# A change to a kernel

A Trainium2 kernel in Tile. Each change is traced through the code before it is run; then its result is given, and at the end why.

## The inputs

From the reference program:

~~~python
D_MODEL = 1024
BATCH = 1
SEQ = 1024
DEPTH = 2
GRID_W = 64
CTX_LEN = 256
N_EVEN = (DEPTH + 1) // 2
N_ODD = DEPTH // 2
EPS = 1e-6
ROPE_THETA = 10000.0
Q_BLOCK = 128
MOD_STD = 0.5
D_RNN = D_MODEL // 2
LRU_BLOCKS = 8
LRU_BS = D_RNN // LRU_BLOCKS
LRU_CONV_W = 4
LRU_PAD = (1, 2)
RG_C = 8.0
LRU_A_MIN = 0.9
LRU_A_MAX = 0.999
MLA_HEADS = 8
MLA_NOPE = 64
MLA_ROPE = 32
MLA_V = (D_MODEL - D_RNN) // MLA_HEADS
MLA_Q_RANK = 3 * D_MODEL // 8
MLA_KV_RANK = D_MODEL // 4
IN_AB = 2 * D_RNN + MLA_Q_RANK + MLA_KV_RANK + MLA_ROPE
DIFF_HEADS = 8
DIFF_DH = D_MODEL // (2 * DIFF_HEADS)
IN_C = 3 * D_MODEL
D_FF = 2816
FFN_CONV_W = 3
FFN_PAD = (1, 1)
kernel_name = 'hybrid_rglru_mla_diffattn_convffn_dit'
~~~

The reference program's inputs, by name, type and shape:

~~~text
x: float32 [1, 1024, 1024]
c: float32 [1, 1024]
ctx: float32 [1, 256, 1024]
c_ctx: float32 [1024]
w_mod: float32 [2, 1024, 6144]
b_mod: float32 [2, 6144]
g_norm1: float32 [2, 1024]
g_norm2: float32 [2, 1024]
w_in_ab: float32 [1, 1024, 1696]
lru_conv_w: float32 [1, 4, 512]
lru_conv_b: float32 [1, 512]
lru_gate_w: float32 [1, 2, 2, 8, 64, 64]
lru_gate_b: float32 [1, 2, 2, 512]
lru_lambda: float32 [1, 2, 512]
mla_g_q: float32 [1, 384]
mla_g_kv: float32 [1, 256]
mla_w_uq: float32 [1, 384, 768]
mla_w_ukv: float32 [1, 256, 1024]
mla_gq_nope: float32 [1, 64]
mla_gk_nope: float32 [1, 64]
mla_gq_rope: float32 [1, 32]
mla_gk_rope: float32 [1, 32]
w_out_ab: float32 [1, 1024, 1024]
w_in_c: float32 [1, 1024, 3072]
diff_gq: float32 [1, 64]
diff_gk: float32 [1, 64]
diff_lam: float32 [1, 4, 64]
diff_g_out: float32 [1, 128]
w_out_c: float32 [1, 1024, 1024]
ffn_w_up: float32 [2, 1024, 5632]
ffn_conv_w: float32 [2, 3, 2816]
ffn_conv_b: float32 [2, 2816]
ffn_w_down: float32 [2, 2816, 1024]
~~~

## The kernel

This version passes the check below. Parts that the changes do not touch are left out, as marked.

~~~python
import math
from contextlib import ExitStack
import numpy as np
import concourse.bass as bass
import concourse.bacc as bacc
import concourse.tile as tile
from concourse import mybir
from concourse.masks import make_identity
from concourse.bass_utils import run_bass_kernel_spmd
F32 = mybir.dt.float32
F32R = mybir.dt.float32r
AF = mybir.ActivationFunctionType
ALU = mybir.AluOpType
AX = mybir.AxisListType
MUL, ADD, SUB = ALU.mult, ALU.add, ALU.subtract
P = 128
D = 1024
KT = D // P
SEQ, CTX = 1024, 256
NTX, NTC = SEQ // P, CTX // P
NT = NTX + NTC
TOK = SEQ + CTX
EPS = 1e-6
DFF = 2816
NF = DFF // P
# ... lines 26 to 30 left out
FRONT0 = "n n n n q n q n q n q n q n q n q n q n q q q"
FRONT1 = """i0 r0 i0 r0 r0 r0 r0 i1 r1 r0 i1 r1 r1 r1 r1 i2 r2 r1 i2 r2 r2 r2 r2 i3 r3 r2 i3 r3 r3 r3 r3
k k k k k k k k k k k r3"""
MODS = dict(f0="", f1="", f2="", f3="", e="p4 p5 p6 p7 p8 p9")
LAM_INIT = 0.8 - 0.6 * math.exp(-0.3)
COLS = {}
# ... lines 37 to 44 left out
NCOL = _n
class K:
    def __init__(self, tc, io):
        self.tc, self.nc, self.io = tc, tc.nc, io
    def sb(self, stack, name, **kw):
        return stack.enter_context(self.tc.tile_pool(name=name, bufs=1, reuse_waits="tile", **kw))
    def ps(self, stack, name):
        return self.sb(stack, name, space=bass.MemoryType.PSUM)
    def round_to(self, eng, out, x):
        nc = self.nc
        if eng == "p":
            nc.gpsimd.tensor_scalar(out, x, 1.0, 1.0, op0=MUL, op1=MUL)
        elif eng == "a":
            nc.scalar.copy(out, x)
        else:
            nc.vector.tensor_copy(out, x)
    def rest(self, eng, out, x, hi):
        e = self.nc.gpsimd if eng == "p" else self.nc.vector
        e.tensor_tensor(out, x, hi.bitcast(F32), op=SUB)
    def unit(self, src, pool=None, bufs=4, heng="p", leng="v"):
        n = src.shape[-1]
        size = 1024 if pool is None else n
        raw = self.W.tile([P, 1024], F32, tag="wr", bufs=3, name="wr")
        self.nc.sync.dma_start(raw[:, :n], src)
        pool = pool or self.W
        hi = pool.tile([P, size], F32R, tag="wh", bufs=bufs, name="wh")
        lo = pool.tile([P, size], F32R, tag="wl", bufs=bufs, name="wl")
        self.round_to(heng, hi[:, :n], raw[:, :n])
        self.rest(leng, lo[:, :n], raw[:, :n], hi[:, :n])
        return hi, lo
    def mm3(self, out, a, b, start, stop):
        mm = self.nc.tensor.matmul
        mm(out, a[0], b[0], start=start, stop=False)
        mm(out, a[1], b[0], start=False, stop=False)
        mm(out, a[0], b[1], start=False, stop=stop)
    def rstd(self, pool, ms, n, p=P, eng="p"):
        nc = self.nc
        y = pool.tile([P, 24], F32, tag="rs_y", bufs=4, name="rs_y")[:p, :n]
        t = pool.tile([P, 24], F32, tag="rs_t", bufs=4, name="rs_t")[:p, :n]
# ... lines 84 to 93 left out
    def col(self, name, i=0, n=1):
        o, w = COLS[name]
        assert i + n <= w
        return self.cols[:, o + i:o + i + n]
    def mod_chunk_pe(self, pool, l, ch):
        nc, io = self.nc, self.io
        ps = self.PS.tile([P, 2, 512], F32, tag="p2", bufs=4, name="modps")
        raws = dict(tag="wr", bufs=3, name="wr") if pool is self.W else dict(tag="mr", bufs=6, name="mr")
        brow = pool.tile([P, 1024], F32, **raws)[0:1, :512]
        nc.sync.dma_start(brow, io["b_mod"][l:l + 1, ch * 512:(ch + 1) * 512])
        for u in range(4):
            raw = pool.tile([P, 1024], F32, **raws)
# ... lines 106 to 110 left out
        rows = self.S.tile([2, 512], F32, tag="mrow", bufs=1, name="mrow")
# ... lines 112 to 121 left out
    def mod_chunk_dve(self, pool, l, ch, nctx):
        nc, io = self.nc, self.io
        if pool is self.W:
            both = pool.tile([P, 1024], F32, tag="wh", bufs=4, name="macc")
            acc = [both[:, c * 512:(c + 1) * 512] for c in range(2)]
        else:
            acc = [pool.tile([P, 512], F32, tag=f"macc{c}", bufs=1, name="macc") for c in range(nctx)]
# ... lines 129 to 131 left out
        for u in range(4):
            raw = self.W.tile([P, 1024], F32, tag="wr", bufs=3, name="wr")
# ... lines 134 to 139 left out
        ps = self.PS.tile([P, 2, 512], F32, tag="p2", bufs=4, name="modps")
        for c in range(nctx):
            if which in (2, 5):
                nc.tensor.matmul(ps[0:1, c, :], self.ones[:, 0:1], acc[c], start=True, stop=True)
                rows = self.S.tile([2, 512], F32, tag="mrow", bufs=1, name="mrow")
                nc.vector.tensor_copy(rows[0:1, :], ps[0:1, c, :])
                nc.sync.dma_start(self.garow[l, which // 3, c][:, (ch % 2) * 512:(ch % 2 + 1) * 512], rows[0:1, :])
            else:
# ... lines 148 to 150 left out
                nc.vector.tensor_copy(self.mcol[l][:, 4 * ch:4 * ch + 4, c], ps[:, c, 0:4])
    def run(self, work, order):
        for x in order.split():
            if x in work:
                next(work[x], None)
            else:
                self.mods0(x)
    def mods0(self, place):
        for x in MODS[place].split():
            if x[0] == "p":
                self.mod_chunk_pe(self.W, 0, int(x[1:]))
            else:
                self.mod_chunk_dve(self.W, 0, int(x[1:]), 2)
    def mod_finish(self, l, half, c):
        a = self.C.tile([P, 8], F32, tag=f"A{l}{half}{c}", name="A")
        b = self.C.tile([P, 8], F32, tag=f"B{l}{half}{c}", name="B")
        o = 24 * half
        self.nc.vector.scalar_tensor_tensor(a, self.mcol[l][:, o + 8:o + 16, c], 1.0,
                                            self.col("g1" if half == 0 else "g2", 8 * l, 8), op0=ADD, op1=MUL)
        self.nc.vector.tensor_copy(b, self.mcol[l][:, o:o + 8, c])
        return a, b
    def ga(self, pool, l, half, c, tag):
        t = pool.tile([P, D], F32, tag=tag, name="ga")
        self.nc.sync.dma_start(t, self.garow[l, half, c].to_broadcast([P, D]))
        return t
    def normV(self, pool, xt, AB, v, n=P, out=None):
        nc = self.nc
        A, B = AB
        xn = xt if out is None else out
        ps = self.PS.tile([P, 2, 512], F32, tag="p2", bufs=4, name="ntp")
        psv = ps.rearrange("p a (b c) -> p (a b) c", c=P)
        ss = pool.tile([P, 1], F32, tag="ss", bufs=4, name="ss")
# ... lines 183 to 193 left out
    def normT(self, pool, xt, AB, uh, ul, c0):
        v = pool.tile([P, KT, P], F32, tag="v", bufs=2, name="v")
        self.normV(pool, xt, AB, v)
        self.split(v, uh[:, :, c0:c0 + P], ul[:, :, c0:c0 + P])
    def split(self, x, hi, lo):
        self.nc.scalar.copy(hi, x)
        self.rest("v", lo, x, hi)
    def lru_prep(self):
        nc, S = self.nc, self.S
        lam = self.col("lam", 0, 8)
        def t(nm):
            return S.tile([P, 8], F32, tag="lp_" + nm, name=nm)
        ng, e, z, z2, s = t("ng"), t("e"), t("z"), t("z2"), t("s")
        nc.vector.tensor_scalar(ng, lam, -1.0, None, op0=MUL)
        nc.vector.tensor_tensor(e, lam, ng, op=ALU.min)
        nc.scalar.activation(e, e, AF.Exp)
        nc.vector.tensor_scalar(z, e, 2.0, None, op0=ADD)
        nc.vector.reciprocal(z, z)
        nc.vector.tensor_mul(z, z, e)
        nc.vector.tensor_mul(z2, z, z)
        n = 21
        nc.vector.memset(s, 1.0 / n)
        for k in range(n - 2, 0, -2):
            nc.vector.tensor_mul(s, s, z2)
            nc.vector.tensor_scalar(s, s, 1.0 / k, None, op0=ADD)
        nc.vector.tensor_mul(s, s, z)
        nc.vector.tensor_scalar(ng, ng, 0.0, None, op0=ALU.max)
        nc.vector.scalar_tensor_tensor(s, s, 2.0, ng, op0=MUL, op1=ADD)
        self.sp8 = self.C.tile([P, 8], F32, tag="sp8", name="sp8")
        self.sp4 = self.C.tile([P, 8], F32, tag="sp4", name="sp4")
        nc.vector.tensor_scalar(self.sp8, s, -8.0, None, op0=MUL)
        nc.vector.tensor_scalar(self.sp4, s, 4.0, None, op0=MUL)
    def lru(self, L, f, xg):
        nc = self.nc
        xr, gel = xg[f]
        xc = L.tile([P, TOK], F32, tag="xc", name="xc")
        nc.vector.tensor_scalar(xc, xr, self.col("lcw", 4 * f + 1), self.col("lcb", f), op0=MUL, op1=ADD)
        for tap, sh in ((0, -1), (2, 1), (3, 2)):
            for s, e in ((0, SEQ), (SEQ, TOK)):
                o0, o1 = (s - sh, e) if sh < 0 else (s, e - sh)
                nc.vector.scalar_tensor_tensor(xc[:, o0:o1], xr[:, o0 + sh:o1 + sh], self.col("lcw", 4 * f + tap),
                                               xc[:, o0:o1], op0=MUL, op1=ADD)
        xh = L.tile([P, TOK], F32R, tag="xh", name="xh")
        xl = L.tile([P, TOK], F32R, tag="xl", name="xl")
        self.round_to("p", xh, xc)
        self.rest("v", xl, xc, xh)
        gh, gl = self.unit(self.io["gate_w"][f], pool=L, bufs=1)
        G = {}
        for d in range(2):
            for g in range(2):
                out = G[d, g] = L.tile([P, TOK], F32, tag=f"gate{d}{g}", name="gate")
                gs = slice((2 * d + g) * P, (2 * d + g + 1) * P)
                w = (gh[:, gs], gl[:, gs])
                yield
                pa = self.PS.tile([P, 2, 512], F32, tag="p2", bufs=4, name="gpa")
                if g == 0:
                    pb = self.PS.tile([P, 2, 512], F32, tag="p2", bufs=4, name="gpb")
                for o, c0, n in ((pa[:, 0, :], 0, 512), (pa[:, 1, :], 512, 512), (pb[:, g, :256], 1024, 256)):
                    self.mm3(o, w, (xh[:, c0:c0 + n], xl[:, c0:c0 + n]), True, True)
                b = self.col("lgb", (2 * d + g) * 4 + f)
                nc.scalar.activation(out[:, 0:SEQ], pa.rearrange("p a b -> p (a b)"), AF.Sigmoid, bias=b)
                nc.scalar.activation(out[:, SEQ:TOK], pb[:, g, :256], AF.Sigmoid, bias=b)
            nc.gpsimd.tensor_tensor(out, out, xc, op=MUL)
        T = [L.tile([P, TOK], F32, tag=f"h{d}", name="t") for d in range(2)]
        for d in range(2):
            nc.scalar.activation(T[d], G[d, 0], AF.Tanh, scale=self.sp4[:, 4 * d + f:4 * d + f + 1])
        for d in range(2):
            nc.scalar.activation(G[d, 0], G[d, 0], AF.Exp, scale=self.sp8[:, 4 * d + f:4 * d + f + 1])
        for d in range(2):
            nc.scalar.activation(T[d], T[d], AF.Sqrt)
        yield
        for d in range(2):
            a, i, h = G[d, 0], G[d, 1], T[d]
            nc.vector.scalar_tensor_tensor(h, a, 1.0, h, op0=ADD, op1=MUL)
            nc.vector.tensor_mul(i, i, h)
            if d == 0:
                nc.vector.tensor_tensor_scan(h[:, SEQ:], a[:, SEQ:], i[:, SEQ:], 0.0, MUL, ADD)
                nc.vector.tensor_tensor_scan(h[:, :SEQ], a[:, :SEQ], i[:, :SEQ], h[:, TOK - 1:TOK], MUL, ADD)
            else:
                def rv(t, s, e):
                    return t[:, s:e][:, ::-1]
                nc.vector.tensor_tensor_scan(rv(h, SEQ, TOK), rv(a, SEQ, TOK), rv(i, SEQ, TOK), 0.0, MUL, ADD)
                nc.vector.tensor_tensor_scan(rv(h, 0, SEQ), rv(a, 0, SEQ), rv(i, 0, SEQ), h[:, SEQ:SEQ + 1], MUL, ADD)
        nc.vector.tensor_add(T[0], T[0], T[1])
        nc.vector.tensor_mul(T[0], T[0], gel)
        nc.sync.dma_start(self.y_d[f], T[0])
    def rope(self, pool, src, Ct, St, dst, H, half, eng):
        nc = self.nc
        w = 4 * half
        A = pool.tile([P, H, w], F32, tag="ropeA", bufs=2, name="ropeA")
        B = pool.tile([P, H, w], F32, tag="ropeB", bufs=2, name="ropeB")
        bc = [P, H, w]
        eng.tensor_tensor(A, src, Ct.unsqueeze(1).to_broadcast(bc), op=MUL)
        eng.tensor_tensor(B, src, St.unsqueeze(1).to_broadcast(bc), op=MUL)
        def halves(t, x):
            return t[:, :, x * 2 * half:(x + 1) * 2 * half].rearrange("p h (y n) -> p h y n", y=2)
        for x in range(2):
            eng.tensor_tensor(halves(dst, x), halves(A, x), halves(B, x)[:, :, ::-1, :], op=ADD)
    def evacT(self, hi, lo, ps, scale):
        nc = self.nc
        if scale is None:
            nc.scalar.copy(hi, ps)
            self.rest("v", lo, ps, hi)
        else:
            nc.scalar.activation(hi, ps, AF.Copy, scale=scale)
            nc.vector.scalar_tensor_tensor(lo, ps, scale, hi.bitcast(F32), op0=MUL, op1=SUB)
    def layer0_front(self):
        nc, io, tc = self.nc, self.io, self.tc
        with ExitStack() as st:
            with ExitStack() as st1:
                U = self.sb(st1, "u0")
                u = [[U.tile([P, KT, n], F32R, tag=f"u{x}{i}", name="u") for x in range(2)]
                     for i, n in enumerate((512, 512, 256))]
                def ut(t):
                    i, j = divmod(t, 4)
                    return [x[:, :, j * P:(j + 1) * P] for x in u[i]]
                with ExitStack() as st2:
                    F = self.sb(st2, "front0")
                    for ch in (2, 3, 0, 1):
                        self.mod_chunk_pe(F, 0, ch)
                    AB = [self.mod_finish(0, 0, c) for c in range(2)]
                    xs, vs = {}, {}
                    def load(t):
                        xs[t] = F.tile([P, D], F32, tag="x", bufs=4, name="x")
                        nc.scalar.dma_start(xs[t], self.h0(t))
                    def norm(t):
                        vs[t] = F.tile([P, KT, P], F32, tag="v", bufs=2, name="v")
                        self.normV(F, xs[t], AB[t >= NTX], vs[t])
                    norms = self.staggering(range(NT), (load, 0), (norm, 1), (lambda t: self.split(vs[t], *ut(t)), 2))
                    latents = self.latents(self.sb(st, "latents", side="right"), ut)
                    work = {"n": norms, "q": latents(0), "k": latents(1)}
                    self.run(work, FRONT0)
                self.lru_prep()
                L = self.sb(st, "lru", side="right")
                def proj(f):
                    w = self.unit(io["w_in_fm"][f])
                    pa = self.PS.tile([P, 2, 512], F32, tag="p2", bufs=4, name="xpa")
                    pb = self.PS.tile([P, 2, 512], F32, tag="p2", bufs=4, name="xpb")
                    for i, o in enumerate((pa[:, 0, :], pa[:, 1, :], pb[:, 0, :256])):
                        for k in range(KT):
                            self.mm3(o, [x[:, k * P:(k + 1) * P] for x in w],
                                     [x[:, k, :] for x in u[i]], k == 0, k == KT - 1)
                    return pa.rearrange("p a b -> p (a b)"), pb[:, 0, :256]
                xg = {}
                def inputs(f):
                    pa, pb = proj(f)
                    gel = L.tile([P, TOK], F32, tag="gel", bufs=2, name="gel")
                    xr = L.tile([P, TOK], F32, tag="xr", bufs=1, name="xr")
                    nc.scalar.copy(xr[:, :SEQ], pa)
                    nc.scalar.copy(xr[:, SEQ:], pb)
                    xg[f] = (xr, gel)
                    yield
                    pa, pb = proj(4 + f)
                    nc.scalar.activation(gel[:, :SEQ], pa, AF.Gelu_apprx_tanh)
                    nc.scalar.activation(gel[:, SEQ:], pb, AF.Gelu_apprx_tanh)
                for f in range(4):
                    work[f"i{f}"], work[f"r{f}"] = inputs(f), self.lru(L, f, xg)
                with tc.manual_schedule(engines={mybir.EngineType.Activation}):
                    self.run(work, FRONT1)
            self.mla_up()
            self.mods0("e")
    def latents(self, L, ut):
        nc, io = self.nc, self.io
        weights, pss = {}, {}
        parts = (("w_in_q", 384, 2, "gq", 0, 3), ("w_in_kv", 288, 3, "gkv", 3, 2))
        def product(item):
            j, t = item
            _, n, per, _, _, _ = parts[j]
            ps = pss[item] = self.PS.tile([P, 2, 512], F32, tag="p2", bufs=4, name="latp")
            for k in range(KT):
                o = (k % per) * n
                self.mm3(ps[:, 0, :n], [x[:, k, :] for x in ut(t)], [x[:, o:o + n] for x in weights[k // per]],
                         k == 0, k == KT - 1)
        def finish(item):
            j, t = item
            _, n, _, gain, k0, nk = parts[j]
            ps = pss.pop(item)
            xn = L.tile([P, 384], F32, tag="lxn", bufs=2, name="xn")
            ss = L.tile([P, 2], F32, tag="lss", bufs=4, name="ss")
            segs = [(0, nk * P)] + ([(nk * P, 32)] if j else [])
            for i, (c, w) in enumerate(segs):
                nc.scalar.activation(xn[:, c:c + w], ps[:, 0, c:c + w], AF.Square, scale=w ** -0.5,
                                     accum_out=ss[:, i:i + 1])
            m = len(segs)
            nc.vector.tensor_scalar(ss[:, :m], ss[:, :m], EPS, None, op0=ADD)
            r = self.rstd(L, ss[:, :m], m)
            for i, (c, w) in enumerate(segs):
                nc.vector.tensor_scalar(xn[:, c:c + w], ps[:, 0, c:c + w], r[:, i:i + 1], None, op0=MUL)
            if j:
                nc.sync.dma_start(self.kr_d[t], xn[:, nk * P:nk * P + 32])
            o = L.tile([P, 2, 3, P], F32R, tag="lo", bufs=2, name="o")
            for k in range(nk):
                nc.tensor.transpose(ps[:, 1, k * P:(k + 1) * P], xn[:, k * P:(k + 1) * P], self.ident)
            for k in range(nk):
                self.evacT(o[:, 0, k, :], o[:, 1, k, :], ps[:, 1, k * P:(k + 1) * P], self.col(gain, k))
            nc.sync.dma_start(self.latT_d[t][:, :, k0:k0 + nk, :], o[:, :, :nk, :].bitcast(F32))
        def weigh(item):
            j, t = item
            wname, n, per, _, _, _ = parts[j]
            for w in range((KT + per - 1) // per if t == 0 else 0):
                weights[w] = self.unit(io[wname][w][:, :min(per, KT - w * per) * n])
        return lambda j: self.staggering([(j, t) for t in range(NT)], (weigh, 0), (product, 0), (finish, 1))
    def mla_up(self):
        nc, io = self.nc, self.io
        with ExitStack() as st:
            M = self.sb(st, "mla")
            uq = [self.unit(io["w_uq"][k]) for k in range(3)]
            ukv = [self.unit(io["w_ukv"][k], pool=M, bufs=2) for k in range(2)]
            qcol = M.tile([P, 1], F32, tag="qcol", name="qcol")
            nc.vector.tensor_scalar(qcol, self.col("gqn"), 96 ** -0.5, None, op0=MUL)
            tabs = {}
            cos = M.tile([P, NTX, 32], F32, tag="cos", name="cos")
            sin = M.tile([P, NTX, 32], F32, tag="sin", name="sin")
            nc.sync.dma_start(cos, io["rope_mla"][0])
            nc.sync.dma_start(sin, io["rope_mla"][1])
            for nm in ("mla_gq_rope", "mla_gk_rope"):
                g = M.tile([P, 32], F32, tag="g" + nm, name="g")
                nc.sync.dma_start(g, io[nm].to_broadcast([P, 32]))
                C = M.tile([P, NTX, 32], F32, tag="C" + nm, name="Ct")
                Sn = M.tile([P, NTX, 32], F32, tag="S" + nm, name="St")
# ... lines 414 to 416 left out
            def rope(t, x, nm, H, out):
                g, C, Sn = tabs[nm]
                if t < NTX:
                    self.rope(M, x, C[:, t, :], Sn[:, t, :], out, H, 8, nc.gpsimd)
                else:
                    nc.gpsimd.tensor_tensor(out, x, g.unsqueeze(1).to_broadcast([P, H, 32]), op=MUL)
            S = {}
            def load(t):
                x = M.tile([P, 2, 5, P], F32R, tag="lat", bufs=2, name="lat")
                nc.gpsimd.dma_start(x, self.latT_d[t])
                kr = M.tile([P, 1, 32], F32, tag="kr", bufs=3, name="kr")
                nc.sync.dma_start(kr[:, 0, :], self.kr_d[t])
                S[t] = (x[:, 0], x[:, 1], kr)
            def products(t):
                lh, ll, kr = S[t]
                pq = self.PS.tile([P, 2, 512], F32, tag="p2", bufs=4, name="pq")
# ... lines 433 to 436 left out
                pk = self.PS.tile([P, 2, 512], F32, tag="p2", bufs=4, name="pk")
# ... lines 438 to 441 left out
                ms = M.tile([P, 24], F32, tag="ms", bufs=2, name="ms")
                sq = M.tile([P, 8, 96], F32, tag="sq", bufs=1, name="sq")
# ... lines 444 to 446 left out
                sq2 = M.tile([P, 8, 64], F32, tag="sq2", bufs=1, name="sq2")
# ... lines 448 to 454 left out
                qs = M.tile([P, 8, 96], F32, tag="qs", bufs=2, name="qs")
                qrn = M.tile([P, 8, 32], F32, tag="qrn", bufs=2, name="qrn")
# ... lines 457 to 463 left out
                kst = M.tile([P, 8, 96], F32, tag="kst", bufs=2, name="kst")
                krn = M.tile([P, 1, 32], F32, tag="krn", bufs=2, name="krn")
                nc.vector.tensor_mul(kst[:, :, 0:64], kv4[:, :, 0:64], rq[:, 16:24].unsqueeze(2).to_broadcast([P, 8, 64]))
                vst = M.tile([P, 8, P], F32R, tag="vst", bufs=2, name="vst")
# ... lines 468 to 474 left out
            def store(t):
                self.headsT(M, S[t][0], qcol, self.q_d, t)
                self.headsT(M, S[t][1], self.col("gkn"), self.k_d, t)
            self.staggered(range(NT), (load, 0), (products, 2), (store, 3))
    def headsT(self, M, x, scale, dst, t):
        nc = self.nc
        ps = self.PS.tile([P, 2, 512], F32, tag="p2", bufs=4, name="hT")
        psv = ps.rearrange("p a (b c) -> p (a b) c", c=P)
        for h in range(8):
            nc.tensor.transpose(psv[0:96, h, :], x[:, h, :], self.ident)
        o = M.tile([96, 2, 8, P], F32R, tag="hTo", bufs=2, name="hTo")
        self.evacT(o[:, 0], o[:, 1], psv[0:96], scale[0:96])
        nc.sync.dma_start(dst[:, :, :, t * P:(t + 1) * P], o.bitcast(F32))
    def mla_attn(self):
        nc, tc = self.nc, self.tc
        with ExitStack() as st:
            A = self.sb(st, "att0")
            PS = self.ps(st, "att0p")
            heads, pairs, units = {}, {}, {}
            def load(h, what):
                H = heads.setdefault(h, {})
                if what in "qk":
                    H[what] = A.tile([96, 2, TOK], F32R, tag=what, bufs=2, name=what)
                    nc.gpsimd.dma_start(H[what], (self.q_d if what == "q" else self.k_d)[:, :, h, :])
                else:
                    H[what] = A.tile([P, NT, P], F32R, tag="v", bufs=2, name="v")
                    nc.gpsimd.dma_start(H[what], self.v_d.rearrange("(t p) h c -> p t h c", p=P)[:, :, h, :])
            def ctx(op, h):
                X = pairs.setdefault(("c", h), {})
                q, k = heads[h]["q"], heads[h]["k"]
                if op == "S":
                    X["S"] = PS.tile([P, 512], F32, tag="tp", bufs=2, name="sc")
# ... lines 507 to 510 left out
                elif op == "m":
                    X["m"] = A.tile([P, 2], F32, tag="mc", bufs=2, name="m")
                    nc.vector.tensor_reduce(X["m"], X["S"].rearrange("p (a b) -> p a b", a=2), axis=AX.X, op=ALU.max,
                                            negate=True)
                elif op == "e":
                    X["p"] = A.tile([P, 512], F32, tag="pc", bufs=1, name="p")
                    X["s"] = A.tile([P, 2], F32, tag="sc", bufs=2, name="s")
# ... lines 518 to 521 left out
                elif op == "r":
                    X["r"] = A.tile([P, 2], F32, tag="rc", bufs=2, name="r")
# ... lines 524 to 528 left out
                elif op == "T":
                    X["T"] = PS.tile([P, 512], F32, tag="tp", bufs=2, name="tc")
# ... lines 531 to 534 left out
                elif op == "h":
                    X["wh"] = A.tile([P, 512], F32R, tag="whc", bufs=1, name="wh")
                    nc.scalar.copy(X["wh"], X["T"])
                elif op == "l":
                    X["wl"] = A.tile([P, 512], F32R, tag="wlc", bufs=1, name="wl")
                    self.rest("v", X["wl"], X["T"], X["wh"])
                elif op == "V":
                    X["po"] = PS.tile([P, 512], F32, tag="tp", bufs=2, name="poc")
# ... lines 543 to 549 left out
            def out(po, h, qp):
                os = A.tile([P, 256], F32, tag="os", bufs=2, name="os")
                nc.scalar.copy(os, po[:, :256])
                for x in range(2):
                    nc.sync.dma_start(self.yb_d[h % 2, :, x, h // 2, qp * 256:(qp + 1) * 256], os[64 * x:64 * x + 64])
            def emit(op, p):
# ... lines 556 to 560 left out
                X = pairs.setdefault(p, {})
                if op[0] == "V":
                    j = int(op[1])
                    if j == 0:
                        X["po"] = PS.tile([P, 512], F32, tag="tp", bufs=2, name="po")
                    for k in range(5 * j, 5 * j + 5):
                        v = heads[h]["v"][:, k, :]
                        nc.tensor.matmul(X["po"][:, :256], v, X["wh"][:, k, :], start=(k == 0), stop=False)
                        nc.tensor.matmul(X["po"][:, :256], v, X["wl"][:, k, :], start=False, stop=(k == NT - 1))
                    return
                if op == "o":
# ... lines 572 to 575 left out
                Y = units.setdefault((p, i), {})
                if op[0] == "S":
                    c0 = 512 * "abc".index(op[1])
                    n = min(512, TOK - c0)
                    if "S" not in Y:
                        Y["S"] = PS.tile([P, 1536], F32, tag="S", bufs=2, name="S")
# ... lines 582 to 584 left out
                elif op[0] == "m":
                    Y["m"] = A.tile([P, 1], F32, tag="m", bufs=4, name="m")
                    nc.vector.tensor_reduce(Y["m"], Y["S"][:, :TOK], axis=AX.X, op=ALU.max, negate=True)
                elif op[0] == "e":
                    Y["p"] = A.tile([P, TOK], F32, tag="p", bufs=4, name="p")
                    Y["s"] = A.tile([P, 1], F32, tag="s", bufs=4, name="s")
                    nc.scalar.activation(Y["p"], Y["S"][:, :TOK], AF.Exp, bias=Y["m"], accum_out=Y["s"])
                elif op[0] == "r":
                    Y["r"] = A.tile([P, 1], F32, tag="r", bufs=4, name="r")
# ... lines 594 to 596 left out
                elif op[0] == "h":
                    if "wh" not in X:
                        X["wh"] = A.tile([P, NT, 256], F32R, tag="wh", bufs=2, name="wh")
                        X["wl"] = A.tile([P, NT, 256], F32R, tag="wl", bufs=2, name="wl")
# ... lines 601 to 605 left out
                else:
                    g = int(op[1])
                    n = min(4, NT - 4 * g)
                    if op[0] == "T":
                        Y["T", g] = PS.tile([P, 512], F32, tag="tp", bufs=2, name="tp")
# ... lines 611 to 614 left out
                    if "wf" not in X:
                        X["wf"] = A.tile([P, NT, 256], F32, tag="wf", bufs=2, name="wf")
                    nc.scalar.copy(X["wf"][:, 4 * g:4 * g + n, i * P:(i + 1) * P],
                                   Y["T", g][:, :n * P].rearrange("p (a b) -> p a b", b=P))
            for w in "kqv":
                load(0, w)
            with tc.manual_schedule():
                self.pipeline(ORDER0, 32, 4, {1: "k", 2: "q", 3: "v"}, load, emit)
    def pipeline(self, order, npair, per, loads, load, emit):
        order = [(op, int(lag)) for op, lag in (x.split(":") for x in order.split())]
        for step in range(npair + max(lag for _, lag in order)):
            h, i = divmod(step, per)
            if i in loads and h + 1 < npair // per:
                load(h + 1, loads[i])
            for op, lag in order:
                if 0 <= step - lag < npair:
                    emit(op, step - lag)
    def out_proj(self, l, w_name, tiles, get_yT, ntok):
        nc, io = self.nc, self.io
        with ExitStack() as st:
            O = self.sb(st, f"out{l}")
            us = [self.unit(io[w_name][k * P:(k + 1) * P, :], pool=None if k < 4 else O) for k in range(KT)]
            gas = [self.ga(O, l, 0, c, f"ga{c}") for c in range(2 if l == 0 else 1)]
            y, h = {}, {}
            def load(t):
                y[t] = get_yT(O, t)
            def mod(t):
                if l == 0 and t < 2:
                    self.mod_chunk_dve(O, 0, 10 + t, 2)
            def product(t):
                xt = O.tile([P, D], F32, tag="x", bufs=2, name="x")
                nc.sync.dma_start(xt, (self.h0 if l == 0 else self.h1)(t))
                ps = self.PS.tile([P, 2, 512], F32, tag="p2", bufs=4, name="ops")
                for b in range(2):
                    for k in range(KT):
                        self.mm3(ps[:, b, :], y[t][k], [x[:, b * 512:(b + 1) * 512] for x in us[k]], k == 0, k == KT - 1)
                h[t] = O.tile([P, D], F32, tag="tmp", bufs=3, name="tmp")
                nc.vector.tensor_mul(h[t], ps.rearrange("p a b -> p (a b)"), gas[t >= NTX])
                nc.gpsimd.tensor_tensor(h[t], h[t], xt, op=ADD)
                nc.sync.dma_start(self.hm_d[t], h[t])
            def norm(t):
                n = min(P, ntok + 2 - t * P)
                if n > 0:
                    xn = O.tile([P, D], F32, tag="xn", bufs=2, name="xn")
                    self.normV(O, h[t], self.AB2[0], self.vT[:, :, t * P:t * P + n], n, xn)
            self.staggered(tiles, (load, 0), (product, 1), (norm, 2), (mod, 4))
    def staggering(self, items, *stages):
        items = list(items)
        for s in range(len(items) + max(lag for _, lag in stages)):
            for fn, lag in stages:
                if 0 <= s - lag < len(items):
                    fn(items[s - lag])
            yield
    def staggered(self, items, *stages):
        for _ in self.staggering(items, *stages):
            pass
    def yT0(self, O, t):
        nc = self.nc
        c = slice(t * P, (t + 1) * P)
        raw = [O.tile([P, 4, P], F32, tag=f"yr{j}", bufs=2, name="yr") for j in range(2)]
        nc.sync.dma_start(raw[0], self.y_d.rearrange("k p t -> p k t")[:, :, c])
        part = O.tile([P, 2, 4, P], F32, tag="yp", bufs=2, name="yp")
# ... lines 677 to 679 left out
        for j in range(2):
            h = O.tile([P, 4, P], F32R, tag=f"yh{j}", bufs=2, name="yh")
            l = O.tile([P, 4, P], F32R, tag=f"yl{j}", bufs=2, name="yl")
# ... lines 683 to 685 left out
    def ffn(self, l, chunks, dst, mod_fn=None, after=None):
        nc, io = self.nc, self.io
        with ExitStack() as st:
            F = self.sb(st, f"ffn{l}")
            AB = self.AB2
            gas = None
            keep = F.tile([P, NF], F32, tag="keep", name="keep")
            mods = list(mod_fn or [])
            todo = []
            for ci, segs in enumerate(chunks):
# ... lines 696 to 698 left out
                uh = [F.tile([P, 642], F32R, tag=f"uh{k}", name="uh") for k in range(KT)]
                ul = [F.tile([P, 642], F32R, tag=f"ul{k}", name="ul") for k in range(KT)]
# ... lines 701 to 705 left out
                for t0 in toks:
                    ht = F.tile([P, D], F32, tag="ht", bufs=5, name="ht")
# ... lines 708 to 710 left out
                def pieces(n):
                    if n <= 512:
                        return [(0, n)]
                    a = (n // 2 + 1) // 2 * 2
                    return [(0, a), (a, n - a)]
                groups = [2] * (NF // 2)
                f0 = 0
                for gi, gn in enumerate(groups):
                    hs = []
                    for f in range(f0, f0 + gn):
                        wa = self.unit(io["ffn_up"][l, f])
                        wg = self.unit(io["ffn_up"][l, NF + f])
                        pg = self.PS.tile([P, 2, 512], F32, tag="p2", bufs=4, name="pg")
                        pa = self.PS.tile([P, 2, 512], F32, tag="p2", bufs=4, name="pa")
# ... lines 725 to 731 left out
                        g = F.tile([P, 644], F32, tag="g", bufs=2, name="g")
# ... lines 733 to 752 left out
                        gc = F.tile([P, 644], F32, tag="gc", bufs=2, name="gc")
# ... lines 754 to 760 left out
                        hh = F.tile([P, 640], F32R, tag="hh", bufs=4, name="hh")
                        hl = F.tile([P, 640], F32R, tag="hl", bufs=4, name="hl")
                        hv = F.tile([P, 640], F32, tag="hv", bufs=1, name="hv")
# ... lines 764 to 771 left out
                        hs.append((hh, hl))
                    us = [self.unit(io["ffn_down"][l, f * P:(f + 1) * P, :], pool=F, bufs=2) for f in range(f0, f0 + gn)]
                    for i, t0 in enumerate(toks):
                        ps = self.PS.tile([P, 2, 512], F32, tag="p2", bufs=4, name="dps")
# ... lines 776 to 779 left out
                        tmp = F.tile([P, D], F32, tag="dtmp", bufs=2, name="dtmp")
# ... lines 781 to 791 left out
    def layer1_front(self):
        nc, io = self.nc, self.io
        with ExitStack() as st:
            U = self.sb(st, "u1")
            u = [[U.tile([P, KT, P], F32R, tag=f"u{x}{t}", name="u") for x in range(2)] for t in range(NT)]
            AB = [self.mod_finish(1, 0, c) for c in range(2)]
            with ExitStack() as st2:
                M = self.sb(st2, "proj1")
                vs = {}
                def load(t):
                    if t < 5:
                        vs[t] = M.tile([P, KT, P], F32, tag="x", bufs=2, name="x")
                        nc.sync.dma_start(vs[t], self.v1_d[t])
                    else:
                        vs[t] = M.tile([P, D], F32, tag="x", bufs=2, name="x")
                        nc.scalar.dma_start(vs[t], self.h1(t))
                def norm(t):
                    if t >= 5:
                        v = M.tile([P, KT, P], F32, tag="v", bufs=1, name="v")
                        self.normV(M, vs[t], AB[t >= NTX], v)
                        vs[t] = v
                    self.split(vs[t], *u[t])
                def table(nm):
                    cos = M.tile([P, NTX, 64], F32, tag="cos", name="cos")
                    sin = M.tile([P, NTX, 64], F32, tag="sin", name="sin")
                    nc.sync.dma_start(cos, io["rope_diff"][0])
                    nc.sync.dma_start(sin, io["rope_diff"][1])
                    g = M.tile([P, 64], F32, tag="g", bufs=2, name="g")
# ... lines 820 to 825 left out
                    return cos, sin, g
                pss, weights, gains = {}, {}, {}
                order = (4, 5, 2, 3, 0, 1)
                def weigh(blk):
                    weights[blk] = [self.unit(io["w_in_c"][blk, w], pool=M if blk % 2 else None) for w in range(4)]
                def project(item):
                    blk, t = item
                    if t == 5 and blk != order[-1]:
                        weigh(order[order.index(blk) + 1])
                    us = weights[blk]
                    ps = pss[item] = self.PS.tile([P, 2, 512], F32, tag="p2", bufs=4, name="pj")
                    for k in range(KT):
                        o = (k % 2) * 512
                        self.mm3(ps[:, 0, :], [x[:, k, :] for x in u[t]],
                                 [x[:, o:o + 512] for x in us[k // 2]], k == 0, k == KT - 1)
                def finish(item):
# ... lines 842 to 848 left out
                    if blk >= 4:
                        vst = M.tile([P, 512], F32, tag="qo", bufs=2, name="vst")
# ... lines 851 to 853 left out
                    sq = M.tile([P, 8, 64], F32, tag="sq", bufs=1, name="sq")
                    p3 = ps[:, 0, :].rearrange("p (h d) -> p h d", d=64)
                    nc.scalar.activation(sq, p3, AF.Square)
                    ms = M.tile([P, 8], F32, tag="ms", bufs=2, name="ms")
# ... lines 858 to 860 left out
                    qn = M.tile([P, 8, 64], F32, tag="qn", bufs=2, name="qn")
                    nc.vector.tensor_mul(qn, p3, r.unsqueeze(2).to_broadcast([P, 8, 64]))
                    qo = M.tile([P, 8, 64], F32, tag="qo", bufs=2, name="qo")
# ... lines 864 to 870 left out
                    o = M.tile([P, 2, 4, P], F32R, tag="qT", bufs=2, name="qT")
                    self.evacT(o[:, 0], o[:, 1], ps[:, 1, :].rearrange("p (h t) -> p h t", t=P), None)
                    hs = slice(4 * (blk % 2), 4 * (blk % 2) + 4)
                    for x in range(2):
                        for m in range(2):
                            dst = self.dk_d[:, hs, x, m, row] if blk >= 2 else self.dq_d[x, :, hs, m, row]
                            nc.sync.dma_start(dst, o[64 * m:64 * m + 64, x].bitcast(F32))
                weigh(4)
                items = [(blk, t) for blk in order for t in range(NT if blk >= 2 else NTX)]
                first = (lambda f: lambda item: f(item[1]) if item[0] == 4 else None)
                self.staggered(items, (first(load), 0), (first(norm), 1), (project, 2), (finish, 3))
    def lam_prep(self):
        nc, S = self.nc, self.S
        raw = self.W.tile([P, 1024], F32, tag="wr", bufs=3, name="lv")
# ... lines 885 to 888 left out
        s = S.tile([P, 2], F32, tag="lsm", name="lsm")
        nc.vector.reduce_sum(s, pr, axis=AX.X)
        nc.scalar.activation(s, s, AF.Exp)
        self.nlam = self.C.tile([P, 1], F32, tag="nlam", name="nlam")
        nc.vector.tensor_sub(self.nlam, s[:, 1:2], s[:, 0:1])
        nc.vector.tensor_scalar(self.nlam, self.nlam, -LAM_INIT, None, op0=ADD)
        self.gout = self.C.tile([P, 1], F32, tag="gouts", name="gouts")
        nc.vector.tensor_scalar(self.gout, self.col("gout"), 1.0 - LAM_INIT, None, op0=MUL)
    def diff_attn(self):
        nc, tc = self.nc, self.tc
        with ExitStack() as st:
            A = self.sb(st, "att1")
            PS = self.ps(st, "att1p")
            s0 = A.tile([P, 8, NTX], F32, tag="s0", name="s0")
            heads, units = {}, {}
            def load(h, what):
                H = heads.setdefault(h, {})
                if what == "k":
                    H["k"] = A.tile([P, 2, 2, TOK], F32R, tag="k", bufs=2, name="k")
                    for a in range(2):
                        nc.gpsimd.dma_start(H["k"][64 * a:64 * a + 64], self.dk_d[:, h])
                elif what == "q":
                    H["q"] = A.tile([P, 2, SEQ], F32R, tag="q", bufs=2, name="q")
                    nc.gpsimd.dma_start(H["q"], self.dq_d.rearrange("x d h m t -> (x d) h m t")[:, h])
                else:
                    H["v"] = A.tile([P, NT, P], F32, tag="v", bufs=2, name="v")
                    nc.sync.dma_start(H["v"], self.dv_d.rearrange("(t p) c -> p t c", p=P)[:, :, h * P:(h + 1) * P])
            def emit(op, p):
# ... lines 917 to 919 left out
                Y = units.setdefault((p, i), {})
                if op[0] == "S":
                    m, j = int(op[1]), "abc".index(op[2])
                    c0, n = 512 * j, min(512, TOK - 512 * j)
                    if ("S", m) not in Y:
                        Y["S", m] = PS.tile([P, 1536], F32, tag="S", bufs=2, name="S")
# ... lines 926 to 928 left out
                elif op[0] == "m":
                    m = int(op[1])
                    Y["m", m] = A.tile([P, 1], F32, tag=f"m{m}", bufs=4, name="m")
                    nc.vector.tensor_reduce(Y["m", m], Y["S", m][:, :TOK], axis=AX.X, op=ALU.max, negate=True)
                elif op[0] == "e":
                    m = int(op[1])
                    Y["p", m] = A.tile([P, TOK], F32, tag=f"p{m}", bufs=4 - m, name="p")
                    if m:
                        Y["s"] = A.tile([P, 1], F32, tag="s", bufs=4, name="s")
                    nc.scalar.activation(Y["p", m], Y["S", m][:, :TOK], AF.Exp, bias=Y["m", m],
                                         accum_out=Y["s"] if m else s0[:, h, t:t + 1])
                elif op[0] == "s":
                    Y["r"] = A.tile([P, 1], F32, tag="r", bufs=4, name="r")
                    nc.vector.reciprocal(Y["r"], Y["s"])
                    Y["tt"] = A.tile([P, 1], F32, tag="tt", bufs=4, name="tt")
# ... lines 944 to 948 left out
                elif op[0] == "T":
                    g = int(op[1])
                    Y["T", g] = PS.tile([P, 512], F32, tag="tp", bufs=2, name="tp")
                    for k in range(min(4, NT - 4 * g)):
                        nc.tensor.transpose(Y["T", g][:, k * P:(k + 1) * P],
                                            Y["p", 0][:, (4 * g + k) * P:(4 * g + k + 1) * P], self.ident)
                elif op[0] == "h":
                    g = int(op[1])
                    n = min(4, NT - 4 * g)
                    if "w" not in Y:
                        Y["w"] = A.tile([P, TOK], F32, tag="w", bufs=4, name="w")
                    c = slice(4 * g * P, (4 * g + n) * P)
                    nc.scalar.copy(Y["w"][:, c], Y["T", g][:, :n * P])
                elif op[0] == "V":
                    j = int(op[1])
                    if j == 0:
                        Y["po"] = PS.tile([P, 512], F32, tag="tp", bufs=2, name="po")
                    for k in range(5 * j, 5 * j + 5):
                        nc.tensor.matmul(Y["po"][:, :P], Y["w"][:, k * P:(k + 1) * P], heads[h]["v"][:, k, :],
                                         start=(k == 0), stop=(k == NT - 1))
                else:
                    os = A.tile([P, P], F32, tag="os", bufs=2, name="os")
                    nc.scalar.copy(os, Y["po"][:, :P])
                    nc.sync.dma_start(self.do_d[t * P:(t + 1) * P, h * P:(h + 1) * P], os)
            for w in "kqv":
                load(0, w)
            with tc.manual_schedule():
                self.pipeline(ORDER1, 32, 4, {1: "k", 2: "q", 3: "v"}, load, emit)
            nc.vector.scalar_tensor_tensor(self.es0, s0.rearrange("p h t -> p t h"), EPS,
                                           s0.rearrange("p h t -> p t h"), op0=MUL, op1=MUL)
    def yT1(self, O, t):
        nc = self.nc
        o = O.tile([P, 8, P], F32, tag="yr", bufs=2, name="yr")
        nc.sync.dma_start(o, self.do_d[t * P:(t + 1) * P, :].rearrange("p (h d) -> p h d", d=P))
        sq = O.tile([P, 8, P], F32, tag="ysq", bufs=1, name="ysq")
        nc.scalar.activation(sq, o, AF.Square)
        ms = O.tile([P, 8], F32, tag="yms", bufs=2, name="yms")
# ... lines 986 to 989 left out
        ps = self.PS.tile([P, 2, 512], F32, tag="p2", bufs=4, name="otp")
# ... lines 991 to 993 left out
        h = O.tile([P, KT, P], F32R, tag="yh", bufs=2, name="yh")
        l = O.tile([P, KT, P], F32R, tag="yl", bufs=2, name="yl")
        self.evacT(h, l, psv, self.gout)
        return [(h[:, k, :], l[:, k, :]) for k in range(KT)]
    def build(self, stop=99):
        nc, tc, io = self.nc, self.tc, self.io
        with ExitStack() as st:
            self.C = self.sb(st, "const")
            self.S = self.sb(st, "small")
            self.W = self.sb(st, "weights")
            DR = self.sb(st, "scratch", space=bass.MemoryType.DRAM)
            for nm, shape in (("q_d", (96, 2, 8, TOK)), ("k_d", (96, 2, 8, TOK)),
# ... lines 1006 to 1008 left out
                setattr(self, nm, DR.tile(list(shape), F32, tag=nm, name=nm))
            self.latT_d = [DR.tile([P, 2, 5, P], F32, tag=f"lt{t}", name="lt") for t in range(NT)]
            self.kr_d = [DR.tile([P, 32], F32, tag=f"kr{t}", name="kr") for t in range(NT)]
            self.hm_d = [DR.tile([P, D], F32, tag=f"hm{t}", name="hm") for t in range(NT)]
            self.h1_d = [DR.tile([P, D], F32, tag=f"h1{t}", name="h1") for t in range(NT)]
            self.v1_d = [DR.tile([P, KT, P], F32, tag=f"v1{t}", name="v1") for t in range(5)]
            self.garow = {(l, h, c): DR.tile([1, D], F32, tag=f"ga{l}{h}{c}", name=f"ga{l}{h}{c}")
                          for l in range(2) for h in range(2) for c in range(2)}
            C = self.C
            self.ident = C.tile([P, P], F32, name="ident")
            make_identity(nc, self.ident)
            self.ones = C.tile([P, 2], F32, name="ones")
            nc.vector.memset(self.ones, 1.0)
            self.mhalf = C.tile([P, 24], F32, name="mhalf")
            nc.vector.memset(self.mhalf, -0.5)
            self.cols = C.tile([P, NCOL], F32, name="cols")
            nc.sync.dma_start(self.cols, io["cols"])
            self.mcol = [C.tile([P, 48, 2], F32, tag=f"mcol{l}", name="mcol") for l in range(2)]
            self.es0 = C.tile([P, NTX, 8], F32, name="es0")
            self.sc = C.tile([P, KT, 2], F32, name="sc")
            for c, nm in enumerate(("c", "cc")):
                v = self.col(nm, 0, 8)
                nc.scalar.activation(self.sc[:, :, c], v, AF.Sigmoid)
                nc.vector.tensor_mul(self.sc[:, :, c], self.sc[:, :, c], v)
            self.h0 = lambda t: io["x"][t * P:(t + 1) * P, :] if t < NTX else io["ctx"][(t - NTX) * P:(t - NTX + 1) * P, :]
            self.h1 = lambda t: self.h1_d[t]
            out = io["out"]
            with ExitStack() as s2:
                self.PS = self.ps(s2, "psA")
                self.layer0_front()
# ... lines 1039 to 1041 left out
            with ExitStack() as s2:
                self.PS = self.ps(s2, "psB")
                self.vT = self.sb(s2, "vT0").tile([P, KT, 642], F32, name="vT")
                self.AB2 = [self.mod_finish(0, 1, c) for c in range(2)]
                self.out_proj(0, "w_out_ab", range(NT), self.yT0, 640)
                mods = [(lambda F, ch=ch: self.mod_chunk_dve(F, 1, ch, 2 if ch < 4 else 1)) for ch in range(12)]
                def after(F, ci):
                    if ci == 0:
                        return [lambda i=i: self.norm_next(F, self.hm_d[5 + i], self.AB2[i >= 3], i) for i in range(5)]
                    AB = self.mod_finish(1, 0, 0)
                    def norm1(i):
                        self.norm_next(F, self.h1_d[i], AB, i)
                        nc.sync.dma_start(self.v1_d[i], self.vT[:, :, i * P:(i + 1) * P])
                    return [lambda i=i: norm1(i) for i in range(5)]
# ... lines 1056 to 1062 left out
            with ExitStack() as s2:
                self.PS = self.ps(s2, "psC")
                self.vT = self.sb(s2, "vT1").tile([P, KT, 514], F32, name="vT")
                self.AB2 = [self.mod_finish(1, 1, 0)]
                self.out_proj(1, "w_out_c", range(NTX), self.yT1, 512)
                def after(F, ci):
                    return [lambda i=i: self.norm_next(F, self.hm_d[4 + i], self.AB2[0], i) for i in range(4)] if ci == 0 else []
                self.ffn(1, [[(0, 512, 0, 1)], [(512, 512, 1, 0)]], lambda t0: out[0, t0:t0 + P, :], None, after)
    def norm_next(self, F, src, AB, i):
        x = F.tile([P, D], F32, tag="x2", bufs=1, name="x2")
        self.nc.sync.dma_start(x, src)
        self.normV(F, x, AB, self.vT[:, :, i * P:(i + 1) * P])
def layout(i):
    def c(a):
        return np.ascontiguousarray(a)
    def colv(v):
        return np.asarray(v).reshape(-1, P).T
# ... lines 1080 to 1115 left out
    cl = np.tile(np.arange(64, dtype=f), rows)
# ... lines 1117 to 1126 left out
def kernel(**inputs):
    arrays = layout({k: np.asarray(v) for k, v in inputs.items()})
    nc = bacc.Bacc("TRN2", target_bir_lowering=False, num_devices=1)
    io = {k: nc.dram_tensor(k, v.shape, F32, kind="ExternalInput").ap() for k, v in arrays.items()}
    io["out"] = nc.dram_tensor("out_0_dram", (1, SEQ, D), F32, kind="ExternalOutput").ap()
    with tile.TileContext(nc, schedule_with_timeline_sim=True) as tc:
        K(tc, io).build()
    r = run_bass_kernel_spmd(nc, [arrays], core_ids=[0])
    return r.results[0]["out_0_dram"]
~~~

## The check

Each version is built for the chip and then run in the instruction-level simulator with its race detector on. The run must end, and the outputs must be finite and agree with the reference within bounds. A version can fail by a data race, a semaphore race, a deadlock, NaN or inf, wrong values, a read of memory that it has not written, or a refusal by the build. The simulator fills memory that was never written with NaN and refuses most reads of bytes that still belong to an earlier tile. Tile gives a tile its slot at its first write; tiles of one tag take their slots in the order in which the code first writes them, while other ready work may be reordered; a deadlock over slots is found when the kernel is built.

## Change 1, to the kernel above

~~~diff
--- before.py
+++ after.py
@@ -28,9 +28,9 @@
 ORDER1 = """e0b:1 oa:2 S1aa:0 S1ca:0 S1ba:0 T1b:2 T2b:2 h1b:2 m1a:0 S0aa:0 smb:1 S0ca:0 S0ba:0 pab:1 T0a:1 pbb:1 m0a:0 h2b:2 e1a:0
 V0b:2 h0a:1 S1ab:0 e0a:0 sma:0 S1cb:0 paa:0 S1bb:0 V1b:2 pba:0 ob:2 T1a:1 h1a:1 S0ab:0 T2a:1 S0cb:0 m1b:0 h2a:1 e1b:0 S0bb:0
 T0b:1 V0a:1 h0b:1 m0b:0 V1a:1"""
-FRONT0 = "n n n n q n q n q n q n q n q n q n q n q q q"
-FRONT1 = """i0 r0 i0 r0 r0 r0 r0 i1 r1 r0 i1 r1 r1 r1 r1 i2 r2 r1 i2 r2 r2 r2 r2 i3 r3 r2 i3 r3 r3 r3 r3
-k k k k k k k k k k k r3"""
+FRONT0 = "n n n q " + "n q " * 9 + "q q"
+FRONT1 = "w0 i0 w1 r0 i0 r0 r0 r0 r0 i1 w2 r1 r0 i1 r1 r1 r1 r1 i2 w3 r2 r1 i2 r2 r2 r2 r2 i3 r3 k r2 i3 r3 r3 r3 r3"
+FRONT2 = "k k k k k k k k k k k k r3"
 MODS = dict(f0="", f1="", f2="", f3="", e="p4 p5 p6 p7 p8 p9")
 LAM_INIT = 0.8 - 0.6 * math.exp(-0.3)
 COLS = {}
@@ -325,8 +325,13 @@
                     self.run(work, FRONT0)
                 self.lru_prep()
                 L = self.sb(st, "lru", side="right")
+                weights = {}
+                def weigh(f):
+                    for g in (f, 4 + f):
+                        weights[g] = self.unit(io["w_in_fm"][g])
+                    yield
                 def proj(f):
-                    w = self.unit(io["w_in_fm"][f])
+                    w = weights[f]
                     pa = self.PS.tile([P, 2, 512], F32, tag="p2", bufs=4, name="xpa")
                     pb = self.PS.tile([P, 2, 512], F32, tag="p2", bufs=4, name="xpb")
                     for i, o in enumerate((pa[:, 0, :], pa[:, 1, :], pb[:, 0, :256])):
@@ -347,9 +352,10 @@
                     nc.scalar.activation(gel[:, :SEQ], pa, AF.Gelu_apprx_tanh)
                     nc.scalar.activation(gel[:, SEQ:], pb, AF.Gelu_apprx_tanh)
                 for f in range(4):
-                    work[f"i{f}"], work[f"r{f}"] = inputs(f), self.lru(L, f, xg)
-                with tc.manual_schedule(engines={mybir.EngineType.Activation}):
+                    work[f"w{f}"], work[f"i{f}"], work[f"r{f}"] = weigh(f), inputs(f), self.lru(L, f, xg)
+                with tc.manual_schedule(engines={mybir.EngineType.Activation, mybir.EngineType.DVE}):
                     self.run(work, FRONT1)
+                self.run(work, FRONT2)
             self.mla_up()
             self.mods0("e")
     def latents(self, L, ut):
@@ -392,7 +398,7 @@
             wname, n, per, _, _, _ = parts[j]
             for w in range((KT + per - 1) // per if t == 0 else 0):
                 weights[w] = self.unit(io[wname][w][:, :min(per, KT - w * per) * n])
-        return lambda j: self.staggering([(j, t) for t in range(NT)], (weigh, 0), (product, 0), (finish, 1))
+        return lambda j: self.staggering([(j, t) for t in range(NT)], (weigh, 0), (product, 1), (finish, 2))
     def mla_up(self):
         nc, io = self.nc, self.io
         with ExitStack() as st:
~~~

### Trace

1. The diff, hunk by hunk.
 - Order strings: `FRONT0` is rebuilt, `FRONT1` gains tokens `w0`..`w3` and one `k`, and the remaining `k` tokens and the last `r3` move to a new `FRONT2`.
 - `layer0_front`, weights: a new dict `weights` and a generator `weigh(f)` call `self.unit` for `f` and `4 + f` (pool W, tags `wr` bufs 3, `wh` and `wl` bufs 4). `proj` reads `weights[f]`.
 - `layer0_front`, schedule: `work` gains the `w` generators, `manual_schedule` also covers DVE, and `FRONT2` runs after that block.
 - `latents`: the lags become weigh 0, product 1, finish 2.

2. Does every generator get enough steps? `staggering` runs `len(items) + max lag` steps, each ending in a yield. For latents this is 10 + 2 = 12. The new `FRONT0` has 3 + 9 = 12 `n` and 1 + 9 + 2 = 12 `q`. Norms has 10 items and lag 2, so 12 steps. Both finish exactly.
 For `k`: one in `FRONT1` and twelve in `FRONT2`, total 13. The thirteenth meets exhaustion, and `next(work[x], None)` swallows it. All twelve working steps run.

3. `lru` yields four times in the gate loop and once before the scans, so six `next` calls are needed.
 - `r0`: one, then four, then one after `w2 r1`, total six.
 - `r1`: one after `w2`, four, then one after `w3 r2`, six.
 - `r2`: one, four, then one after `k`, six.
 - `r3`: one, four, and the one ending `FRONT2`, six.
 `inputs` yields once and each `i` occurs twice, so both halves run. Each `weigh(f)` does both units before its only yield, so one `w` token suffices. No token misses `work`, so the `MODS[place]` lookup is never reached with an unknown key.

4. Do products in `FRONT0` read `u` columns before `split` writes them? After `n n n`, norms steps 0 to 2 are done and split(0) is written. The first `q` only weighs. The next pair is norms step 3, split(1), then q step 1, product(0). In the middle, q step 6 multiplies t = 5 after split(6). At the end, the pair for q step 9 has split(9) done and multiplies t = 8; the last two `q` are product(9) with finish(8), then finish(9). The writer is always earlier in the code, closed by `vs[t], *ut(t)` at norms lag 2.

5. Does the new lag break the `pss` hand-over? At step s the order is product(s-1), then finish(s-2). `pss.pop(item)` therefore finds the tile stored one step earlier. At step 1, finish is guarded by `0 <= s - lag`. At most two latent PSUM tiles are live at once among four `p2` slots, the same distance as lags 0 and 1 gave.

6. The `wh`/`wl` slots are the main suspicion: two units per `w` token on four slots. Is a slot wanted before its former tile has had its last use?
 - The q weights take four units, all read by the end of `FRONT0`.
 - `w0` takes slots 0 and 1 for 0 and 4.
 - `w1` takes 2 and 3 for 1 and 5.
 - `w2` takes 0 and 1 for 2 and 6. The second `i0` (proj(4)) stands before the first `i1`, hence before `w2`, so 0 and 4 are finished.
 - `w3` takes 2 and 3 for 3 and 7. The second `i1` follows `r1 r0` and precedes `i2 w3`, so 1 and 5 are finished.
 - The `k` in `FRONT1` runs weigh for t = 0: (8 + 2) // 3 = 3 units, slots 0, 1, 2, holding 2, 6 and 3. The second `i2` comes before `i3`, and the first `i3` (proj(3)) comes before `k`. All three are finished.
 - Weight 7 stays in slot 3 until the second `i3`, after `k`. A fourth unit would have reached it, but range gives only three.
 Every release lies earlier in the code than the claim on its slot.

7. Does `proj` always find its key and its written bytes? `w0` precedes the first `i0`, `w1` the first `i1`, `w2` the first `i2`, `w3` the first `i3`, and each fills both `f` and `4 + f`. `unit` writes `[:, :n]`, with n the source width. The slice `k * P:(k + 1) * P` is the one used earlier on the same source, so the read extent is unaltered. The `weights` and `weigh` of `latents` are local to that method and do not collide. Its dict is reused by j = 1, which rewrites keys 0 to 2 at `k`, after all j = 0 products were emitted.

8. Can DVE in code order stall forever? The order of DVE instructions is now the code's, as is ACT's. A cycle would need an instruction waiting for something emitted later.
 - `w1` places its two `rest` subtractions before `r0`. They need `hi` from GpSimd and a free `wl` slot, both satisfied by earlier code.
 - `w2`'s subtractions need the release of 0 and 4 by PE matmuls in `i0`, whose inputs were emitted before.
 - `r1`'s first `tensor_scalar` reads `xr`, copied by ACT in the first `i1`. It writes `xc`, whose last reader for f = 0 is the GpSimd multiply in the fifth `r0`, earlier.
 - The sixth `r0` reads `T` and `gel`; `gel` of f = 0 was written in the second `i0`. `gel` has two slots.
 - `xr`, bufs 1, is rewritten by the first `i1` after the first `r0` read it.
 - `wr`, three slots, is released by each unit's own `round_to` and `rest`.
 - The lru gate unit's L-pool `wh`, bufs 1, waits for gate matmuls in the fifth `r` of the former f, again earlier.
 Emission order is itself a legal order, so no cycle closes here.

9. PSUM: does the early `k` take a bank out of order? Product has lag 1, so that `k` touches no `p2` tile. The lru `pb` spans two successive `r` tokens, with no other PSUM user between `g == 0` and `g == 1`: after the first `r` following the second `i`, the tokens are four plain `r`. Each pair of gates therefore uses three of four slots. Closed.

10. Lifetimes: `self.run(work, FRONT2)` is indented inside the `st1` block, so the `u0` pool still stands for the latent products. `latents` and `lru` belong to `st`. The final `r3` writes `y_d[3]` before `mla_up`. The 288-column kv weights sit in W until `mla_up` asks for slots, after the products were emitted. Does leaving the manual block lose an order? Dependencies and semaphores are Tile's for every engine, so only the ordering preference ends.

11. Operand legality: no new instruction form appears; `rest` stays an SBUF subtraction on DVE, and `round_to` stays on GpSimd away from PSUM. On same-engine read-after-write, the Trainium skill's Vector page warns that the DRAIN alone does not make a following read safe; Tile inserts the semaphores. Parts reported as left out are not needed for these closures.

12. Weighing: nothing found is a fault. The riskiest new access is the third kv unit overwriting the slot of weight 3 while weight 7 is pending; `FRONT1`'s `i3 r3 k r2 i3` together with the three-unit range closes it. The arithmetic is unchanged, since only order moves. Residual doubt is in how the scheduler treats a DVE order forced by code together with slot claims. The forecast is a pass.

Verdict before the run: it passes the check (chance of passing: 86 in 100).

### Result

The version passed the check.

## Why change 1 passed

A near version read memory that it had not written, or went out of bounds:

~~~text
RuntimeError: Attempt to read data for sbuf tensor u_157 (id: 18) accessed memory that's uninitialized
~~~

From that version to this one:

~~~diff
--- before.py
+++ after.py
@@ -29,5 +29,5 @@
 V0b:2 h0a:1 S1ab:0 e0a:0 sma:0 S1cb:0 paa:0 S1bb:0 V1b:2 pba:0 ob:2 T1a:1 h1a:1 S0ab:0 T2a:1 S0cb:0 m1b:0 h2a:1 e1b:0 S0bb:0
 T0b:1 V0a:1 h0b:1 m0b:0 V1a:1"""
-FRONT0 = "n n n q n q n q n q n q n q n q n q n q q q q"
+FRONT0 = "n n n q " + "n q " * 9 + "q q"
 FRONT1 = "w0 i0 w1 r0 i0 r0 r0 r0 r0 i1 w2 r1 r0 i1 r1 r1 r1 r1 i2 w3 r2 r1 i2 r2 r2 r2 r2 i3 r3 k r2 i3 r3 r3 r3 r3"
 FRONT2 = "k k k k k k k k k k k k r3"
~~~

The place most easily broken is the count of `n` tokens. `norms` has ten items and a largest lag of 2, so `staggering` needs 12 steps, and step 11 alone calls `self.split(vs[t], *ut(t))` for t = 9. The passing line `"n n n q " + "n q " * 9 + "q q"` holds 3 + 9 = 12 `n` and 1 + 9 + 2 = 12 `q`.

The near version's line holds 11 `n` and 11 `q`. Its `norms` stops after step 10, which splits t = 8. The eleventh `q` then runs product(9), which reads `ut(9)`: columns 128 to 255 of the 256-wide pair, never written. That fits "sbuf tensor u_157" and "uninitialized". The message names no reader, so product(9) is likely; the later `proj` reads the same columns. The string is the only difference, so this cause is well pinned. `run` does not complain of an unfinished generator.

The deciding rule comes from the code (one token, one `next`) and from the message's refusal of unwritten bytes. The weight slots also hold: each `w` token follows the last `proj`, or the last latent `product`, that reads the weights it displaces, and `range` gives the early `k` only three units.

The trace in hindsight. No step's conclusion proves false here. Step 9 miscounts in passing: the four plain `r` stand directly after the second `i` and all four run gates, so only three follow the first of them; its three of four slots still holds. Step 2 decided it by counting 12 `n` and 12 `q` against 12 steps each, and step 4 followed the count to "split(9) done" before product(9). Step 12 called the kv weight slot the riskiest access; the near run failed at the token count instead, which steps 2 and 4 had already closed.

The result settles step 12's doubt for this build: code order on DVE together with the slot claims built and ran without a deadlock, a race or a wrong value in the simulator. Nothing about the chip is settled by it. The closures used printed lines.

To carry over. When a change alters a token string that drives generators, or the lags behind it, count each token of a `staggering` generator against items plus largest lag and every other token against the `next` calls its generator needs, and check that each writing step comes before the step that reads what it wrote.
